# A change to a kernel

A Trainium2 kernel in raw Bass. Each change is traced through the code before it is run; then its result is given, and at the end why.

## The inputs

From the reference program:

~~~python
D_MODEL = 1024
BATCH = 1
SEQ = 512
DEPTH = 1
DEC_BATCH = 8
DEC_SEQ = 4
PAST_LEN = 256
PAGE_SIZE = 128
RET_HEADS = 4
RET_DK = 128
RET_DV = 128
RET_WIDTH = RET_HEADS * RET_DV
RET_CHUNK = 128
MOBA_HEADS = 8
MOBA_DH = 64
MOBA_WIDTH = MOBA_HEADS * MOBA_DH
MOBA_BLOCK = 256
MOBA_TOPK = 3
MOBA_QBLOCK = 128
N_GROUPS = 4
EXPERTS_PER_GROUP = 8
N_EXPERTS = N_GROUPS * EXPERTS_PER_GROUP
EXPERT_TOPK = 2
EXPERT_HIDDEN = 128
ALPHA = (2 * DEPTH) ** 0.25
BETA = (8 * DEPTH) ** -0.25
LN_EPS = 1e-5
W_IN = 4 * RET_WIDTH + 3 * MOBA_WIDTH + 2 * D_MODEL
kernel_name = "hybrid_retention_moba_hmoe_step"
F32 = jnp.float32
~~~

The reference program's inputs, by name, type and shape:

~~~text
x_prompt: float32 [1, 512, 1024]
x_sample: float32 [8, 4, 1024]
cache_k: float32 [1, 20, 128, 8, 64]
cache_v: float32 [1, 20, 128, 8, 64]
state_ret: float32 [1, 8, 4, 128, 128]
page_table: int32 [8, 2]
w_in: float32 [1, 1024, 5632]
b_merge: float32 [1, 2048]
gn_g: float32 [1, 512]
w_br_ret: float32 [1, 512, 1024]
w_br_moba: float32 [1, 512, 1024]
w_out: float32 [1, 1024, 1024]
ln1_g: float32 [1, 1024]
ln1_b: float32 [1, 1024]
w_router_group: float32 [1, 1024, 4]
b_router_group: float32 [1, 4]
w_router_expert: float32 [1, 4, 1024, 8]
b_router_expert: float32 [1, 4, 8]
w_exp_gate: float32 [1, 32, 1024, 128]
w_exp_up: float32 [1, 32, 1024, 128]
w_exp_down: float32 [1, 32, 128, 1024]
ln2_g: float32 [1, 1024]
ln2_b: float32 [1, 1024]
~~~

## The kernel

This version passes the check below. Parts that the changes do not touch are left out, as marked.

~~~python
from contextlib import ExitStack
import numpy as np
import concourse.bass as bass
from concourse import mybir
F32 = mybir.dt.float32
F32R = mybir.dt.float32r
I32 = mybir.dt.int32
U32 = mybir.dt.uint32
ALU = mybir.AluOpType
ACT = mybir.ActivationFunctionType
AX = mybir.AxisListType.X
P = 128
D = 1024
KD = D // P
NP, NS = 512, 32
T = NP + NS
HALF = T // 2
# ... lines 18 to 21 left out
RH, MH, DH = 4, 8, 64
G = 512
NE, NG, EPG = 32, 4, 8
# ... lines 25 to 44 left out
CO = {}
_o = 0
for _n, _w in _CW:
    CO[_n] = (_o, _w)
# ... lines 49 to 96 left out
        self.eng, self.sem, self.n = eng, sem, 0
# ... lines 98 to 105 left out
def hybrid_step(nc, xT_d, x_d, w_tiles, w_out_d, w_router, b_router, b_merge, gn_g, ln1_g, ln1_b, ln2_g, ln2_b,
# ... lines 107 to 109 left out
    with ExitStack() as ctx:
        def sb(name, shape, dt=F32):
            return ctx.enter_context(nc.sbuf_tensor(name, shape, dt))
        def sem(name):
            return ctx.enter_context(nc.semaphore(name))
        OM, TM = 0, 2560
        XT = TM + 5 * 2560
        FM = XT + KD * T
        RING = 5120
        EW = 3 * D
        ARENA = RING + 8 * EW
        WO = RING
        assert FM + 16 * T <= ARENA and WO + 10 * D <= XT
        def under(pad, tensors):
            with ExitStack() as here:
                if pad:
                    here.enter_context(nc.sbuf_tensor(f"pad_{tensors[0][0]}", [P, pad], F32))
                return [here.enter_context(nc.sbuf_tensor(n, shape, F32R)) for n, shape in tensors]
        w_hi1, w_lo1 = under(0, [("w_hi1", [P, D]), ("w_lo1", [P, D])])
        o_r, = under(FM, [("o_parts", [P, 16, T])])
        M_LO, R_LO, M_HI, R_HI = 0, 4, 8, 12
        m_lo, = under(XT, [("merged_lo", [P, KD, T])])
        wo_early, = under(WO, [("w_out_early", [P, 5, 2, D])])
        arena = sb("arena", [P, ARENA])
        def tile3(base, a, b, rows=P):
            return arena[0:rows, base:base + a * b].rearrange("p (a b) -> p a b", a=a)
# ... lines 136 to 140 left out
        x_tm = tile3(0, TT, D)
        def expert(s):
            if s >= 8:
                return (cst[:, P:P + EW], scratch[:, 2048:2048 + EW],
# ... lines 145 to 147 left out
        xa_hi, xa_lo = under(0, [("xa_hi", [P, KD, T]), ("xa_lo", [P, KD, T])])
        wo_late, m_hi = under(0, [("w_out_late", [P, 3, 2, D]), ("merged_hi", [P, 2, KD, P])])
        work = sb("work", [P, 2 * KD * T])
        def wo_part(k, lo):
            return wo_early[:, k, lo, :] if k < 5 else wo_late[:, k - 5, lo, :]
        def wo_raw(k):
            return arena[:, WO + (2 * k + 1) * D:WO + (2 * k + 2) * D] if k < 5 else work[:, (2 * k - 9) * D:(2 * k - 8) * D]
        merged = tile3(XT, KD, T)
        kv_s = tile3(XT, 4, 1024)
        rst = arena[:, XT + 4096:XT + 4352].rearrange("p (u v) -> p u v", u=2)
# ... lines 158 to 162 left out
        picked = arena[:, RING:RING + 2 * TT * D].rearrange("p (t c n) -> p t c n", t=TT, c=2)
        dg = work[:, 0:1024].rearrange("p (c t n) -> p c t n", c=2, t=4)
        dgs = work[0:NS, 8192:8192 + 2 * NS].rearrange("p (c n) -> p c n", c=2)
# ... lines 166 to 177 stand in the diff
        sd = scratch[:, 2560:3840]
        qbd = scratch[:, 3840:4864].rearrange("p (c q) -> p c q", c=4)
        qds = scratch[:, 4864:4992].rearrange("p (h q) -> p h q", h=RH)
        sds = scratch[:, 4992:5120].rearrange("p (h q) -> p h q", h=RH)
# ... lines 182 to 187 left out
        kd4, rv4, rg4, xs = (arena[:, spare + n * P:spare + (n + 1) * P] for n in range(4))
        pt_n = tile3(spare + 512, 3, P)
        oTs = tile3(spare + 896, 4, NS)
# ... lines 191 to 198 stand in the diff
        logs = scratch[:, 2048:2048 + TT * 36].rearrange("p (t n) -> p t n", t=TT)
        rtr = scratch[:, 2304:5120]
        oh_lo = work[:, 0:2 * TT * P].rearrange("p (n q) -> p n q", n=2 * TT)
# ... lines 202 to 220 left out
        ps = ctx.enter_context(nc.psum_tensor("ps", [P, 8, 512], F32))
        def C(name, rows=P):
            o, w = CO[name]
            return cst[0:rows, o:o + w]
# ... lines 225 to 230 left out
        s_cst = sem("constants_loaded")
        s_pt = sem("page_table_loaded")
        s_kp = sem("key_pages_loaded")
        s_vp = sem("value_pages_loaded")
        s_mv = sem("sample_rows_moved")
        s_idle = sem("idle_written")
        s_rst = sem("head_state_stored")
        s_st = sem("states_loaded")
        s_sto = sem("states_stored")
        s_proj = sem("proj_done")
        s_pev = sem("proj_evacuated")
        s_tr = sem("group_transposed")
        s_trd = sem("token_major_written")
# ... lines 244 to 256 left out
        s_spl = sem("gate_and_branch_weights_split")
        s_tile = sem("gate_and_branch_tiles_done")
# ... lines 259 to 262 left out
        s_s = sem("scores_ready")
        s_su = sem("scores_used")
# ... lines 265 to 268 left out
        s_o = sem("products_ready")
# ... lines 270 to 275 left out
        s_cgs = sem("gates_ready")
        s_cb = sem("branches_done")
        s_cbu = sem("branches_used")
        s_mg = sem("merged_ready")
# ... lines 280 to 336 left out
        lohi = sb("lohi", [P, 2, 2, TT], I32)
        def moba(p):
# ... lines 339 to 360 stand in the diff
            return {jb: n for n, jb in enumerate([jb for k, jb in ORDER if k == kind])}
        S_IDX, T_IDX, O_IDX = places("S"), places("T"), places("O")
        nS, nT, nO = len(S_IDX), len(T_IDX), len(O_IDX)
        EXP_IDX = {jb: n for n, jb in enumerate([jb for k, jb in ORDER if k == "S" and jb[0] in ("moba", "samp")])}
        def used(jb):
            return S_IDX[jb] + 1
        def turns_done(jb):
            return T_IDX[jb] + 1
        def done(*jb):
            return O_IDX[jb] + 1
        def logit(u, qb):
            return lg_m[:, u, L_OFF[qb]:L_OFF[qb] + P * (qb + 1)]
        def probs_t(u, kb):
# ... lines 374 to 381 stand in the diff
            return 6 + O_IDX[jb] % 2
        TILES = [("a", 0), ("b", 0), ("a", 1), ("b", 1)]
        for _n in range(KD):
# ... lines 385 to 390 stand in the diff
        def pair_slots(n):
            return 2 * n % SLOTS, (2 * n + 1) % SLOTS
        def wd(s, half):
            return expert(s)[:, 2 * D + half * 512:2 * D + (half + 1) * 512]
        @block.sync
        def _(sp):
# ... lines 397 to 443 left out
            def store_states(g):
                sp.wait_ge(s_su, used(("skv", g, 3)))
                sp.dma_start(sto[:, 4 * g:4 * g + 4], st.rearrange("k (b h) v -> k b h v", b=4)).then_inc(s_sto, 16)
            rpv = ret_prompt.rearrange("d b h k v -> (d b h) k v")
            def store_head(h):
                sp.wait_ge(s_ou, done("rets", h))
                sp.dma_start(rpv[h], rst[:, h % 2]).then_inc(s_rst, 16)
            def load_tile(m):
                kind, n = TILES[m]
                sp.dma_start(w_ring[:, m % 4, :], w_tile(TILE_AT[kind][n])).then_inc(s_w[m % 4], 16)
            sp.wait_ge(s_kst, 32)
            load_states(0)
# ... lines 456 to 463 left out
            sp.wait_ge(s_s, used(("samp", 0)))
# ... lines 465 to 470 left out
            sp.wait_ge(s_o, done("sampv", 0))
            key_pages(1)
            store_head(2)
            sp.wait_ge(s_s, used(("samp", 1)))
# ... lines 475 to 477 left out
            sp.wait_ge(s_su, used(("moba", 3, 1, 3)))
# ... lines 479 to 482 left out
            for m in range(4, 3 * KD):
                sp.wait_ge(s_spl, m - 3)
# ... lines 485 to 490 left out
            sp.wait_ge(s_tile, M_OF[("b", KD - 1)] + 1)
            for k in range(5, KD):
                load_wo(k)
            sp.wait_ge(s_tile, 3 * KD)
# ... lines 495 to 497 left out
            sp.wait_ge(s_mg, 10)
            sp.dma_start(ln_g, ln1_g.partition_broadcast(P)).then_inc(s_ln1, 16)
            sp.dma_start(ln_b, ln1_b.partition_broadcast(P)).then_inc(s_ln1, 16)
            GU = 2 * D
            def load_parts(s, rows):
                sp.dma_start(expert(s)[:, 0:GU], rows[:, 0:GU]).then_inc(s_e[s], 16)
                sp.dma_start(expert(s)[:, GU:EW], rows[:, GU:EW]).then_inc(s_ed[s], 16)
# ... lines 505 to 507 left out
            for t in range(TT):
                sp.wait_ge(s_x1, t + 1)
                rows = P if t < 4 else NS
                sp.dma_start(x1_d[t * P:t * P + rows], x_tm[0:rows, t, :]).then_inc(s_x1s, 16)
# ... lines 512 to 550 left out
                sp.wait_ge(s_fin, t + 1)
                sp.dma_start(y_prompt[0, t * P:(t + 1) * P, :], x_tm[:, t, :]).then_inc(s_out, 16)
            sp.wait_ge(s_finl, 1)
            sp.dma_start(y_sample.rearrange("b l n -> (b l) n"), x_tm[0:NS, 4, :]).then_inc(s_out, 16)
            sp.wait_ge(s_sto, 32)
            sp.wait_ge(s_x1s, 16 * TT)
            sp.wait_ge(s_rst, 64)
            sp.wait_ge(s_out, 16 * (2 + TT))
        @block.tensor
        def _(pe):
            mm = nc.tensor.matmul
            def tr(out, in_, rows):
                return nc.tensor.transpose(out, in_, ident[0:rows, 0:rows])
            def split_products(out, b, k_w, x_hi, x_lo, k_x, cols, start, stop):
                w = slice(k_w * P, (k_w + 1) * P)
                mm(out, w_hi[b][:, w], x_hi[:, k_x, cols], start=start, stop=False)
                mm(out, w_hi[b][:, w], x_lo[:, k_x, cols], start=False, stop=False)
                return mm(out, w_lo[b][:, w], x_hi[:, k_x, cols], start=False, stop=stop)
            def project_split(b, bank, half, x_hi, x_lo, first=False):
                for k in range(KD):
                    if first and k % (KD // XQ) == 0:
                        pe.wait_ge(s_xs, k // (KD // XQ) + 1)
                    m = split_products(ps[:, bank, 0:HALF], b, k, x_hi, x_lo, k,
                                       slice(half * HALF, (half + 1) * HALF), k == 0, k == KD - 1)
                return m
            pe.sem_inc(s_tr, 2)
            pe.sem_inc(s_gu, 1)
            def group(i, token_major):
                for j in range(4):
# ... lines 580 to 582 left out
                    project_split(j % 2, 2 * (j % 2), 0, xa_hi, xa_lo, first=j == 0 and token_major)
                    project_split(j % 2, 2 * (j % 2) + 1, 1, xa_hi, xa_lo).then_inc(s_proj, 1)
# ... lines 585 to 602 left out
            pe.wait_ge(s_trd, 22)
            pe.wait_ge(s_fmc, 10)
            pe.wait_ge(s_cst, 16)
# ... lines 606 to 612 stand in the diff
                        m = mm(ps[0:NS, b, h * NS:(h + 1) * NS], fm[:, 4 * FM_OF[RK] + h, NP:T],
                               fm[:, 4 * FM_OF[RQ] + h, NP:T], start=True, stop=True)
                elif jb[0] == "moba":
                    _, p, u, qb = jb
                    rows = slice(u * DH, (u + 1) * DH)
                    m = mm(ps[:, b, 0:P * (qb + 1)], fm[rows, 4 * FM_OF[MQ] + p, qb * P:(qb + 1) * P],
                           fm[rows, 4 * FM_OF[MK] + p, 0:P * (qb + 1)], start=True, stop=True)
                elif jb[0] == "ret":
                    _, h, kb = jb
                    m = mm(ps[:, b, 0:NP - kb * P], fm[:, 4 * FM_OF[RK] + h, kb * P:(kb + 1) * P],
                           fm[:, 4 * FM_OF[RQ] + h, kb * P:NP], start=True, stop=True)
                elif jb[0] == "samp":
# ... lines 625 to 628 left out
                    for c in range(4):
                        for s in range(4):
                            mm(ps[NS * s:NS * (s + 1), b, past], qbd[:, c, (4 * g + s) * NS:(4 * g + s + 1) * NS],
                               kv_s[:, s, c * PAST:(c + 1) * PAST], start=c == 0, stop=c == 3, skip_group_check=True)
                    for c in range(4):
                        m = mm(ps[:, b, new], qbd[:, c, 4 * g * NS:4 * (g + 1) * NS],
                               fm[:, 4 * FM_OF[MK] + c, NP:T], start=c == 0, stop=c == 3, skip_group_check=True)
                else:
                    _, g, h = jb
                    rows = slice(h * NS, (h + 1) * NS)
# ... lines 639 to 641 left out
                    m = mm(ps[:, b, :], kd4[rows, :], vm[rows, :, :].rearrange("p s v -> p (s v)"),
                           start=True, stop=True)
                m.then_inc(s_s, 1)
            def turns(jb):
# ... lines 646 to 649 left out
                if jb[0] == "moba":
                    _, p, u, kb = jb
                    if kb == 0:
                        pe.wait_ge(s_pn, 8 * p + 4 * u + 4)
                    for qb in range(kb, 4):
                        m = tr(ps[:, b, (qb - kb) * P:(qb - kb + 1) * P], logit(u, qb)[:, kb * P:(kb + 1) * P], P)
                else:
                    g = jb[1]
                    new, past = new_past(g)
                    pe.wait_ge(s_exp, EXP_IDX[("samp", g)] + 1)
# ... lines 660 to 663 left out
            def products(jb):
# ... lines 665 to 668 left out
                if jb[0] == "pv":
                    p = jb[1]
                    for kb in range(4):
                        pe.wait_ge(s_tu, turns_done(("moba", p, 1, kb)))
                        for u in range(2):
                            m = mm(ps[u * DH:(u + 1) * DH, b, kb * P:NP], mv_t[:, kb, (2 * p + u) * DH:(2 * p + u + 1) * DH],
                                   probs_t(u, kb), start=kb == 0, stop=kb == 3, skip_group_check=True)
                elif jb[0] == "reto":
                    h = jb[1]
                    pe.wait_ge(s_su, used(("ret", h, 3)))
                    for qb in range(4):
                        for kb in range(qb + 1):
                            o = KT_OFF[kb] + (qb - kb) * P
                            m = mm(ps[:, b, qb * P:(qb + 1) * P], sd[:, o:o + P], rv_t[:, kb, h * P:(h + 1) * P],
                                   start=kb == 0, stop=kb == qb)
                elif jb[0] == "rets":
                    h = jb[1]
                    pe.wait_ge(s_kdec, 1)
                    for kb in range(4):
                        m = mm(ps[:, b, 0:P], rk_t[:, kb, h * P:(h + 1) * P], rv_t[:, kb, h * P:(h + 1) * P],
                               start=kb == 0, stop=kb == 3)
                elif jb[0] == "cross":
                    g = jb[1]
                    if g == 0:
                        pe.wait_ge(s_su, used(("inner",)))
                        for h in range(RH):
                            mm(ps[h * NS:(h + 1) * NS, b, 0:P], sds[0:NS, h, :], rv_t[0:NS, 4, h * P:(h + 1) * P],
# ... lines 696 to 698 left out
                    for s in range(4):
                        for h in range(RH):
                            m = mm(ps[h * NS:(h + 1) * NS, b, 0:P], qm[:, s, h, :], st[:, 4 * s + h, :],
                                   start=g == 1 and s == 0, stop=s == 3, skip_group_check=True)
                elif jb[0] == "sampv":
                    g = jb[1]
                    pe.wait_ge(s_tu, turns_done(("samp", g)))
                    pe.wait_ge(s_vp, 128 * (g + 1))
                    for pg in range(NPG):
                        for s in range(4):
                            mm(ps[NS * s:NS * (s + 1), b, :], pt_n[:, pg, NS * s:NS * (s + 1)],
                               kv_s[:, s, pg * 512:(pg + 1) * 512], start=pg == 0, stop=False, skip_group_check=True)
                    m = mm(ps[:, b, :], pt_n[0:NS, 2, :], mv_t[0:NS, 4, :], start=False, stop=True, skip_group_check=True)
                else:
                    g = jb[1]
                    pe.wait_ge(s_ou, done("sampv", g))
                    for c in range(4):
                        m = mm(ps[:, b, c * 16:(c + 1) * 16], om_s[:, c * P:(c + 1) * P], C("fold"), start=True, stop=True)
                m.then_inc(s_o, 1)
# ... lines 718 to 730 stand in the diff
                elif kind == "T":
                    turns(jb)
                elif kind == "O":
                    products(jb)
                elif kind == "G":
# ... lines 736 to 749 left out
            def branches(m):
                n = TILES[m][1]
                pe.wait_ge(s_spl, m + 1)
# ... lines 753 to 756 left out
                for br_, (hi, lo) in enumerate(((R_HI, R_LO), (M_HI, M_LO))):
                    for half in range(2):
                        cols = slice(half * HALF, (half + 1) * HALF)
# ... lines 760 to 770 stand in the diff
                    gate(m)
            def turn_x1(t):
                r = P if t < 4 else NS
# ... lines 774 to 778 left out
            def router(t):
                r = P if t < 4 else NS
                pe.wait_ge(s_x1c, t + 1)
                for k in range(KD):
                    m = mm(ps[0:r, 6, t * 36:(t + 1) * 36], x1T[:, t % 2, k, 0:r], wr[:, k, :],
# ... lines 784 to 786 left out
            pe.wait_ge(s_cgs, 16)
            pe.wait_ge(s_cbu, 9)
            for t in range(TT):
# ... lines 790 to 792 left out
                for half in range(2):
                    out, cols = ps[0:r, 2 * (t % 2) + half, :], slice(half * 512, (half + 1) * 512)
                    for k in range(KD):
                        if t == 0 and half == 0:
                            if k == 0:
                                pe.wait_ge(s_ml, 1)
                            elif k == KD - 1:
# ... lines 800 to 802 left out
                        elif half == 0 and k == 0:
                            pe.wait_ge(s_ml, t + 2)
                        hi, lo = m_hi[:, t % 2, k, 0:r], m_lo[:, k, t * P:t * P + r]
                        mm(out, hi, wo_part(k, 0)[:, cols], start=k == 0, stop=False)
                        mm(out, hi, wo_part(k, 1)[:, cols], start=False, stop=False)
                        m = mm(out, lo, wo_part(k, 0)[:, cols], start=False, stop=k == KD - 1)
# ... lines 809 to 818 left out
            sel = rtr[:, 0:TT * NE].rearrange("p (t e) -> p t e", t=TT)
            rank_of = ps[:, 7, 0:(TT + 1) * NE].rearrange("p (t e) -> p t e", t=TT + 1)
            mm(rank_of[:, 0], C("before"), sel[:, 0], start=True, stop=True)
            for s in range(TT):
                mm(rank_of[:, s + 1:TT + 1], C("ones"), sel[:, s:s + 1].to_broadcast([P, TT - s, NE]),
# ... lines 824 to 894 left out
            for t in range(TT):
# ... lines 896 to 902 left out
                for half in range(2):
                    cols = slice(half * 512, (half + 1) * 512)
# ... lines 905 to 909 left out
        def _(act):
            A = nc.scalar.activation
# ... lines 912 to 916 left out
            act.dma_start(bm[:], b_merge).then_inc(s_par, 16)
# ... lines 918 to 921 left out
            def to_stage(i, copied):
                for j in range(4):
# ... lines 924 to 928 left out
                    A(stage[:, j % 2].rearrange("p (h c) -> p h c", h=2), ps[:, 2 * (j % 2):2 * (j % 2) + 2, 0:HALF],
# ... lines 930 to 936 left out
            A(rg_t[:, 0:4, :], rg_t[:, 0:4, :], ACT.Silu)
            A(rg_t[0:NS, 4, :], rg_t[0:NS, 4, :], ACT.Silu).then_inc(s_sig, 1)
            for g in (MQ, RQ):
                for j in range(4):
                    act.wait_ge(s_proj, 4 * g + j + 1)
                    A(fm[:, 4 * FM_OF[g] + j, :].rearrange("p (h c) -> p h c", h=2),
                      ps[:, 2 * (j % 2):2 * (j % 2) + 2, 0:HALF], ACT.Identity,
# ... lines 944 to 946 left out
            def biases(p):
                if p == 0:
                    act.wait_ge(s_sp, 27)
                else:
                    act.wait_ge(s_su, used(("moba", p - 1, 1, 3)))
                for u in range(2):
                    m = A(bt[:, u], C("dist"), ACT.Identity, scale=SLOPES[2 * p + u])
                m.then_inc(s_bt, 1)
            def probs(jb):
                act.wait_ge(s_su, used(jb))
                if jb[0] == "moba":
                    _, p, u, qb = jb
                    l, at = logit(u, qb), 4 * u + qb
                    A(l, l, ACT.Exp, bias=nmax[:, at:at + 1], scale=-1.0, accum_out=ssum[:, at:at + 1]).then_inc(s_exp, 1)
                else:
                    A(lg_s[:], lg_s[:], ACT.Exp, bias=nmax_s, scale=-1.0, accum_out=ssum_s).then_inc(s_exp, 1)
            def copy_probs(jb):
                act.wait_ge(s_t, turns_done(jb))
                b = t_bank(T_IDX[jb])
                if jb[0] == "moba":
                    _, p, u, kb = jb
                    if p > 0:
                        act.wait_ge(s_o, done("pv", p - 1))
                    A(probs_t(u, kb), ps[:, b, 0:NP - kb * P], ACT.Identity).then_inc(s_tu, 1)
                else:
                    if jb[1] > 0:
# ... lines 973 to 978 stand in the diff
                    probs(jb)
                elif kind == "B" and jb[0] < 4:
                    biases(jb[0])
                elif kind == "T":
                    copy_probs(jb)
                elif kind == "O" and jb[0] == "pv":
                    act.wait_ge(s_o, O_IDX[jb] + 1)
                    A(o_r[:, M_HI + jb[1], 0:NP], ps[:, o_bank(jb), :], ACT.Identity).then_inc(s_ohm, 1)
                elif kind == "O" and jb == ("sel", 1):
# ... lines 988 to 1004 stand in the diff
                cols = slice(t * P, (t + 1) * P) if t < 4 else slice(NP, T)
# ... lines 1006 to 1013 stand in the diff
            def merged_high(t, k0=0, k1=KD):
                r = P if t < 4 else NS
# ... lines 1016 to 1022 stand in the diff
                    wo_high((m - 11) // 2)
            for k in range(5, KD):
                wo_high(k)
            act.wait_ge(s_mg, KD - 1 + 2)
            merged_high(0, 0, KD - 1)
            act.wait_ge(s_mg, KD + 2)
            merged_high(0, KD - 1, KD)
            merged_high(1)
            def std(n, r):
                act.wait_ge(s_var, n + 1)
                A(lsd[0:r, n:n + 1], lmv[0:r, n % 2, 1:2], ACT.Sqrt, bias=C("eps", r)).then_inc(s_std, 1)
            for t in range(TT):
# ... lines 1035 to 1037 left out
                std(t, r)
# ... lines 1039 to 1041 left out
                for q in range(2):
                    m = A(x1T[:, t % 2, 4 * q:4 * q + 4, 0:r],
# ... lines 1044 to 1046 left out
            A(dgl, dgl, ACT.Exp).then_inc(s_gexp, 1)
            act.wait_ge(s_gexp_i, 2)
            A(dm, dm, ACT.Exp).then_inc(s_gexp, 1)
            act.wait_ge(s_idx, 1)
            for c in range(2):
                A(dgs[:, c], ident[0:NS, 0:NS], ACT.Identity, scale=wts[0:NS, c, 4:5])
            A(scaled_id, ident, ACT.Identity, scale=ALPHA).then_inc(s_dg, 1)
            def copy_tokens(n, u):
# ... lines 1055 to 1057 left out
                for q in range(2):
                    m = A(xgT[:, u, 4 * q:4 * q + 4, :], ps[:, q, :].rearrange("p (c n) -> p c n", c=4), ACT.Identity)
                m.then_inc(s_xc, 1)
            def silu(n, u):
                act.wait_ge(s_gu, n + 2)
                A(sg[:, u], ps[:, 2 + u, 0:P], ACT.Silu).then_inc(s_sl, 1)
            def copy_hidden(n, u):
                act.wait_ge(s_ht, n + 1)
                A(hidT[:, u], ps[:, 2 + u, 2 * P:3 * P], ACT.Identity).then_inc(s_hc, 1)
# ... lines 1067 to 1076 left out
            A(yo[:, 1, 512:1024], ps[:, 7, :], ACT.Identity).then_inc(s_yl, 1)
# ... lines 1078 to 1088 left out
            for t in range(TT):
                std(TT + t, P if t < 4 else NS)
                if t < 4:
                    act.wait_ge(s_cen, t + 1)
                    act.wait_ge(s_rs, t + 1)
                    A(x_tm[:, t, :], x_tm[:, t, :], ACT.Identity, scale=lsd[:, TT + t:TT + t + 1]).then_inc(s_nrm, 1)
        @block.gpsimd
        def _(pool):
            pv = nc.gpsimd
# ... lines 1098 to 1119 left out
            pv.tensor_tensor(rg_t[0:NS, 4, :], rg_t[0:NS, 4, :], gng[0:NS], ALU.mult).then_inc(s_rg, 1)
# ... lines 1121 to 1143 left out
            pool.wait_ge(s_o, done("cross", 0))
            pool.wait_ge(s_s, used(("skv", 0, 3)))
# ... lines 1146 to 1148 left out
            def gather(dst, at, done):
                pv.indirect_dma_start(dst, None, x1_d, bass.IndirectOffsetOnAxis(at.bitcast(U32), 0),
                                      bounds_check=T - 1, oob_is_err=False).then_inc(done, 16)
            def scatter(at, src, done):
                pv.indirect_dma_start(rows_d, bass.IndirectOffsetOnAxis(at.bitcast(U32), 0), src, None,
                                      bounds_check=ROWS - 1, oob_is_err=False).then_inc(done, 16)
# ... lines 1155 to 1171 left out
            with pool.If(nov > 0):
                with pool.Fori(0, nov) as i:
# ... lines 1174 to 1177 left out
                    pv.tensor_tensor(idle[:], C("eps"), C("eps"), ALU.add).then_inc(s_idle, 1)
# ... lines 1179 to 1181 left out
                    pv.tensor_tensor(idle[:], C("eps"), C("eps"), ALU.add).then_inc(s_idle, 1)
# ... lines 1183 to 1185 left out
                    pv.tensor_tensor(idle[:], C("eps"), C("eps"), ALU.add).then_inc(s_ovd, 1)
            for t in range(TT - 1):
                pool.wait_ge(s_nrm, t + 1)
                pv.tensor_tensor(x_tm[:, t, :], x_tm[:, t, :], ln_b, ALU.add).then_inc(s_fin, 1)
        @block.vector
        def _(dve):
# ... lines 1192 to 1194 left out
            dve.sem_inc(s_mg, 2)
# ... lines 1196 to 1198 left out
            def split_weights(b, j, loaded, split_before, done):
                dve.wait_ge(s_w[j], loaded)
                v.tensor_copy(w_hi[b][:], w_ring[:, j, :]).then_inc(s_hi, 1)
                dve.wait_ge(s_hi, split_before + 1)
                v.tensor_tensor(w_lo[b][:], w_ring[:, j, :], w_hi[b][:].bitcast(F32), ALU.subtract).then_inc(done, 1)
# ... lines 1204 to 1227 left out
            def scores(jb):
                bank = s_bank(jb)
                dve.wait_ge(s_s, used(jb))
# ... lines 1231 to 1233 left out
                elif jb[0] == "moba":
                    _, p, u, qb = jb
                    w, at = P * (qb + 1), 4 * u + qb
                    if p > 0:
                        dve.wait_ge(s_t, turns_done(("moba", p - 1, u, 3)))
# ... lines 1239 to 1241 left out
                elif jb[0] == "samp":
                    g = jb[1]
                    if g > 0:
                        dve.wait_ge(s_t, turns_done(("samp", 0)))
                    m = v.tensor_tensor_reduce(lg_s[:], ps[:, bank, 0:NS + PAST], C("sbias")[:, NS * g:NS * g + NS + PAST],
                                               -1.0, BIG, ALU.add, ALU.min, nmax_s)
                elif jb[0] == "ret":
                    _, h, kb = jb
                    w = NP - kb * P
                    if h > 0:
                        dve.wait_ge(s_o, done("reto", h - 1))
                    m = v.tensor_tensor(sd[:, KT_OFF[kb]:KT_OFF[kb] + w], ps[:, bank, 0:w],
                                        C("decay").rearrange("p (h n) -> p h n", h=RH)[:, h, 0:w], ALU.mult)
                else:
                    _, g, h = jb
                    dve.wait_ge(s_o, done("cross", g))
# ... lines 1258 to 1260 left out
                m.then_inc(s_su, 1)
            def invert(jb):
                if jb[0] == "moba":
                    _, p, u = jb
                    dve.wait_ge(s_exp, EXP_IDX[("moba", p, u, 3)] + 1)
# ... lines 1266 to 1272 left out
            def products(jb):
                bank = o_bank(jb)
                dve.wait_ge(s_o, O_IDX[jb] + 1)
                if jb[0] == "pv":
                    p = jb[1]
                    dve.wait_ge(s_ohm, p + 1)
                    m = v.tensor_tensor(o_r[:, M_LO + p, 0:NP], ps[:, bank, :], o_r[:, M_HI + p, 0:NP].bitcast(F32),
                                        ALU.subtract)
                elif jb[0] == "reto":
                    h = jb[1]
                    v.tensor_copy(rk_t[:, 0:4, h * P:(h + 1) * P], ps[:, bank, :].rearrange("p (t n) -> p t n", t=4))
                    for qb in range(4):
                        m = v.bn_stats(gstat[:, 4 * h + qb, :], ps[:, bank, qb * P:(qb + 1) * P])
                elif jb[0] == "rets":
                    h = jb[1]
                    if h >= 2:
                        dve.wait_ge(s_rst, 16 * (h - 1))
                    m = v.tensor_copy(rst[:, h % 2], ps[:, bank, 0:P])
                elif jb[0] == "cross":
                    if jb[1] == 0:
                        m = v.tensor_copy(xs, ps[:, bank, 0:P])
                    else:
                        m = v.tensor_tensor(xs, xs, ps[:, bank, 0:P], ALU.add)
                elif jb[0] == "sampv":
                    if jb[1] > 0:
                        dve.wait_ge(s_o, done("sel", 0))
# ... lines 1299 to 1305 left out
                if jb[0] == "reto":
                    dve.wait_ge(s_ou, done(*jb))
# ... lines 1308 to 1311 left out
                elif jb == ("cross", 1):
                    dve.wait_ge(s_ou, done(*jb))
                    ch.link(v.bn_stats(gstat[:, 4 * RH, :], xs))
                    v.bn_aggr(gmv[:, 4 * RH, :], gstat[:, 4 * RH, :])
            def norm_rows():
# ... lines 1317 to 1325 left out
                    v.tensor_tensor(rg_t[:, t, :], rg_t[:, t, :], rk_t[:, t, :], ALU.mult).then_inc(s_gn, 1)
                n = 4 * RH
                ch.link(v.tensor_scalar(xs, xs, gmv[:, n, 0:1], gstd[:, n:n + 1], ALU.subtract, ALU.mult))
# ... lines 1329 to 1341 stand in the diff
                elif kind == "R":
                    invert(jb)
                elif kind == "O":
                    products(jb)
                elif (kind, jb) == ("N", ("rows",)):
# ... lines 1347 to 1353 stand in the diff
                cols = slice(t * P, (t + 1) * P) if t < 4 else slice(NP, T)
                if t == 2:
# ... lines 1356 to 1362 stand in the diff
            def merge(n):
                dve.wait_ge(s_cgs, 2 * n + 2)
                dve.wait_ge(s_tile, M_OF[("r", n)] + 1)
                mg = merged[:, n, :].rearrange("p (h c) -> p h c", h=2)
                tb = t_b.rearrange("p (h c) -> p h c", h=2)
                g = gate_s[:, n % 2].rearrange("p m (h c) -> p m h c", h=2)
                dve.wait_ge(s_mg, n + 2)
                v.tensor_tensor(mg, g[:, 0], ps[:, 4:6, 0:HALF], ALU.mult)
                v.tensor_tensor(tb, g[:, 1], ps[:, 6:8, 0:HALF], ALU.mult).then_inc(s_cbu, 1)
                dve.wait_ge(s_cbu, n + 2)
                v.tensor_tensor(mg, mg, tb, ALU.add).then_inc(s_mg, 1)
# ... lines 1374 to 1376 left out
            def merged_low(t, n, k0=0, k1=KD):
                cols = slice(t * P, t * P + (P if t < 4 else NS))
# ... lines 1379 to 1385 stand in the diff
                if 13 <= m <= 21 and m % 2 == 1:
                    wo_low((m - 13) // 2)
# ... lines 1388 to 1422 left out
            def tmp(o, *shape):
# ... lines 1424 to 1427 left out
                elif len(shape) == 3:
                    a = a.rearrange("p (a b c) -> p a b c", a=shape[0], b=shape[1])
                return a
            sel = tmp(0, TT, NE)
# ... lines 1432 to 1473 left out
            tt_(sel, s1.rearrange(flat), s2.rearrange(flat), ALU.add).then_inc(s_msk, 1)
# ... lines 1475 to 1581 left out
            def centre(t):
# ... lines 1583 to 1585 left out
                for q in range(2):
                    cols = slice(q * 512, (q + 1) * 512)
# ... lines 1588 to 1653 left out
~~~

## The check

Each version is built for the chip and then run in the instruction-level simulator with its race detector on. The run must end, and the outputs must be finite and agree with the reference within bounds. A version can fail by a data race, a semaphore race, a deadlock, NaN or inf, wrong values, a read of memory that it has not written, or a refusal by the build. The simulator fills memory that was never written with NaN and refuses most reads of bytes that still belong to an earlier tile.

## Change 1, to the kernel above

~~~diff
--- before.py
+++ after.py
@@ -166,12 +166,13 @@
         scaled_id = work[:, 8256:8256 + P]
         w_ring = sb("w_ring", [P, 4, D])
         xg = [work[:, 0:1024], work[:, 1024:2048], w_ring[:, 3, :], work[:, 7168:8192]]
+        w_hi2, w_lo2 = under(CO["decay"][0], [("w_hi2", [P, D]), ("w_lo2", [P, D])])
         cst = sb("cst", [P, NCONST])
         wr = sb("wr", [P, KD, NG + NE])
         br = sb("br", [P, NG + NE])
         bm = sb("bm", [P, 16])
         w_hi0, w_lo0 = under(3072, [("w_hi0", [P, D]), ("w_lo0", [P, D])])
-        w_hi, w_lo = [w_hi0, w_hi1], [w_lo0, w_lo1]
+        w_hi, w_lo = [w_hi0, w_hi1, w_hi2], [w_lo0, w_lo1, w_lo2]
         scratch = sb("scratch", [P, 5120])
         small = sb("small", [P, 2, 9])
         lg_m = scratch[:, 0:2560].rearrange("p (u n) -> p u n", u=2)
@@ -191,8 +192,8 @@
         lg_s = sb("lg_s", [P, NS + PAST])
         gng = arena[:, 2048:2048 + G]
         stage = scratch[:, 0:1088].rearrange("p (u t) -> p u t", u=2)
-        gate_s = scratch[:, 0:2176].rearrange("p (u m t) -> p u m t", u=2, m=2)
-        t_b = scratch[:, 2176:2720]
+        gate_s = scratch[:, 2560:4736].rearrange("p (u m t) -> p u m t", u=2, m=2)
+        t_b = scratch[:, 0:544]
         x1T = scratch[:, 3072:5120].rearrange("p (u k t) -> p u k t", u=2, k=KD)
         ln_g = scratch[:, 0:1024]
         ln_b = scratch[:, 1024:2048]
@@ -339,22 +340,26 @@
             return [("S", ("moba", p, u, qb)) for qb in range(4) for u in range(2)] + [("B", (p + 1,))]
         def ret(h):
             return [("S", ("ret", h, kb)) for kb in range(4)]
-        def turned(p):
-            return [("T", ("moba", p, u, kb)) for u in range(2) for kb in range(4)]
         def inv(p):
             return [("R", ("moba", p, u)) for u in range(2)]
         def skv(g):
             return [("S", ("skv", g, h)) for h in range(RH)]
         def O(*jb):
             return [("O", jb)]
-        ORDER = ([("S", ("inner",))] + moba(0) + [("S", ("samp", 0))] + O("cross", 0) + inv(0) + skv(0)
-                 + [("R", ("samp", 0))] + turned(0)
-                 + moba(1) + ret(0) + O("pv", 0) + O("rets", 0) + inv(1) + [("T", ("samp", 0))] + O("reto", 0)
-                 + ret(1) + O("sampv", 0) + O("rets", 1) + turned(1) + O("sel", 0) + O("reto", 1)
-                 + moba(2) + ret(2) + O("pv", 1) + [("S", ("samp", 1))] + O("rets", 2) + inv(2) + O("cross", 1)
-                 + O("reto", 2) + ret(3) + [("R", ("samp", 1))] + turned(2) + O("rets", 3) + skv(1) + O("reto", 3)
-                 + moba(3) + O("pv", 2) + [("T", ("samp", 1)), ("N", ("std",)), ("W", (0,))] + inv(3) + O("sampv", 1)
-                 + [("N", ("rows",))] + turned(3) + O("sel", 1) + [("G", (0,))] + O("pv", 3))
+        def turned(p, u):
+            return [("T", ("moba", p, u, kb)) for kb in range(4)]
+        def fill(m):
+            return [("G", (m,))]
+        def fill_weights(m):
+            return [("W", (m,))]
+        ORDER = ([("S", ("inner",))] + moba(0) + [("S", ("samp", 0))] + O("cross", 0) + ret(0) + inv(0) + O("rets", 0)
+                 + turned(0, 0) + skv(0) + O("reto", 0) + turned(0, 1) + [("R", ("samp", 0))]
+                 + moba(1) + ret(1) + O("pv", 0) + [("T", ("samp", 0))] + O("rets", 1) + O("sampv", 0) + inv(1)
+                 + O("reto", 1) + turned(1, 0) + ret(2) + O("sel", 0) + turned(1, 1) + O("rets", 2) + O("reto", 2)
+                 + moba(2) + ret(3) + O("pv", 1) + [("S", ("samp", 1))] + O("rets", 3) + inv(2) + O("reto", 3)
+                 + turned(2, 0) + O("cross", 1) + skv(1) + turned(2, 1) + [("R", ("samp", 1))] + fill_weights(0)
+                 + moba(3) + O("pv", 2) + [("T", ("samp", 1)), ("N", ("std",))] + fill(0) + inv(3) + O("sampv", 1)
+                 + turned(3, 0) + fill_weights(1) + [("N", ("rows",))] + turned(3, 1) + fill(1) + O("sel", 1) + O("pv", 3))
         KT_OFF = [0, 512, 896, 1152]
         L_OFF = [0, 128, 384, 768]
         def places(kind):
@@ -374,8 +379,9 @@
             return pt[:, u, KT_OFF[kb]:KT_OFF[kb] + NP - kb * P]
         def new_past(g):
             return (slice(0, NS), slice(NS, NS + PAST)) if g == 0 else (slice(PAST, PAST + NS), slice(0, PAST))
+        LATE = S_IDX[("moba", 3, 0, 0)]
         def s_bank(jb):
-            return S_IDX[jb] % 4
+            return S_IDX[jb] % (4 if S_IDX[jb] < LATE else 2)
         def t_bank(n):
             return 4 + n % 2
         def o_bank(jb):
@@ -385,6 +391,10 @@
             TILES += [("r", _n)] + ([("a", _n + 2), ("b", _n + 2)] if _n + 2 < KD else [])
         TILE_AT = {"a": [28 + n for n in range(KD)], "b": [36 + 2 * n for n in range(KD)],
                    "r": [37 + 2 * n for n in range(KD)]}
+        def w_buf(m):
+            return 2 if m == 0 or m % 2 == 1 else 1
+        def g_bank(m):
+            return 2 if m < 2 or TILES[m][0] == "b" else 0
         M_OF = {tile: m for m, tile in enumerate(TILES)}
         def wgu(s, k):
             return expert(s)[:, 2 * k * P:2 * (k + 1) * P]
@@ -606,7 +616,9 @@
             def scores(jb):
                 k = S_IDX[jb]
                 b = s_bank(jb)
-                if k >= 4:
+                if k >= LATE:
+                    pe.wait_ge(s_su, k - 1)
+                elif k >= 4:
                     pe.wait_ge(s_su, k - 3)
                 if jb[0] == "inner":
                     for h in range(RH):
@@ -718,13 +730,17 @@
             def gate(m):
                 kind, n = TILES[m]
                 pe.wait_ge(s_spl, m + 1)
-                if m < 2:
+                if m == 0:
+                    pe.wait_ge(s_su, LATE)
+                elif m == 1:
+                    pe.wait_ge(s_cgs, 1)
+                elif m == 2:
                     pe.wait_ge(s_su, nS)
                 else:
                     pe.wait_ge(s_cgs, 2 * n - 1 if kind == "a" else 2 * n)
-                b = 0 if kind == "a" else 2
-                project_split(m % 2, b, 0, xa_hi, xa_lo)
-                project_split(m % 2, b + 1, 1, xa_hi, xa_lo).then_inc(s_tile, 1)
+                b = g_bank(m)
+                project_split(w_buf(m), b, 0, xa_hi, xa_lo)
+                project_split(w_buf(m), b + 1, 1, xa_hi, xa_lo).then_inc(s_tile, 1)
             for kind, jb in ORDER:
                 if kind == "S":
                     scores(jb)
@@ -760,11 +776,11 @@
                         for k in range(4):
                             w = slice((4 * br_ + k) * P, (4 * br_ + k + 1) * P)
                             out = ps[:, 4 + 2 * br_ + half, 0:HALF]
-                            mm(out, w_hi[m % 2][:, w], o_r[:, hi + k, cols], start=k == 0, stop=False)
-                            mm(out, w_hi[m % 2][:, w], o_r[:, lo + k, cols], start=False, stop=False)
-                            x = mm(out, w_lo[m % 2][:, w], o_r[:, hi + k, cols], start=False, stop=k == 3)
+                            mm(out, w_hi[w_buf(m)][:, w], o_r[:, hi + k, cols], start=k == 0, stop=False)
+                            mm(out, w_hi[w_buf(m)][:, w], o_r[:, lo + k, cols], start=False, stop=False)
+                            x = mm(out, w_lo[w_buf(m)][:, w], o_r[:, hi + k, cols], start=False, stop=k == 3)
                 x.then_inc(s_tile, 1)
-            for m in range(1, 3 * KD):
+            for m in range(2, 3 * KD):
                 if TILES[m][0] == "r":
                     branches(m)
                 else:
@@ -973,6 +989,16 @@
                         act.wait_ge(s_o, done("sampv", 0))
                     A(pt_n[:, 0:2, :].rearrange("p k q -> p (k q)"), ps[:, b, 0:2 * P], ACT.Identity)
                     A(pt_n[0:NS, 2, :], ps[0:NS, b, 2 * P:3 * P], ACT.Identity).then_inc(s_tu, 1)
+            def gate_values(m):
+                kind, n = TILES[m]
+                u = 0 if kind == "a" else 1
+                act.wait_ge(s_tile, m + 1)
+                if m == 0:
+                    act.wait_ge(s_o, done("reto", 3))
+                if n >= 2:
+                    act.wait_ge(s_mg, 2 + n - 1)
+                A(gate_s[:, n % 2, u].rearrange("p (h c) -> p h c", h=2), ps[:, g_bank(m):g_bank(m) + 2, 0:HALF], ACT.Sigmoid,
+                  bias=bm[:, 8 * u + n:8 * u + n + 1]).then_inc(s_cgs, 1)
             biases(0)
             for kind, jb in ORDER:
                 if kind == "S" and jb[0] in ("moba", "samp"):
@@ -988,17 +1014,11 @@
                     act.wait_ge(s_ou, done("sel", 1))
                     act.wait_ge(s_qs, 1)
                     A(o_r[:, M_HI:M_HI + 4, NP:T], oTs, ACT.Identity).then_inc(s_otc, 1)
+                elif kind == "G":
+                    gate_values(jb[0])
                 elif (kind, jb) == ("N", ("std",)):
                     act.wait_ge(s_gst, 1)
                     A(gstd[:], gmv[:, :, 1], ACT.Sqrt, bias=C("eps")).then_inc(s_gsq, 1)
-            def gate_values(m):
-                kind, n = TILES[m]
-                u = 0 if kind == "a" else 1
-                act.wait_ge(s_tile, m + 1)
-                if n >= 2:
-                    act.wait_ge(s_mg, 2 + n - 1)
-                A(gate_s[:, n % 2, u].rearrange("p (h c) -> p h c", h=2), ps[:, 2 * u:2 * u + 2, 0:HALF], ACT.Sigmoid,
-                  bias=bm[:, 8 * u + n:8 * u + n + 1]).then_inc(s_cgs, 1)
             for t in range(TT):
                 act.wait_ge(s_ot, t + 1)
                 b = t_bank(nT + t)
@@ -1006,8 +1026,6 @@
                 r = P if t < 4 else NS
                 A(o_r[:, R_HI:R_HI + 4, cols], ps[:, b, 0:4 * r].rearrange("p (c n) -> p c n", c=4), ACT.Identity
                   ).then_inc(s_otc, 1)
-                if t == 0:
-                    gate_values(0)
             def wo_high(k):
                 act.wait_ge(s_wo[k], 16)
                 A(wo_part(k, 0), wo_raw(k), ACT.Identity).then_inc(s_woh, 1)
@@ -1016,7 +1034,7 @@
                 if t >= 2:
                     act.wait_ge(s_y, t - 1)
                 A(m_hi[:, t % 2, k0:k1, 0:r], merged[:, k0:k1, t * P:t * P + r], ACT.Identity).then_inc(s_mh, 1)
-            for m in range(1, 3 * KD):
+            for m in range(2, 3 * KD):
                 if TILES[m][0] != "r":
                     gate_values(m)
                 if 11 <= m <= 19 and m % 2 == 1:
@@ -1329,13 +1347,14 @@
                 v.tensor_tensor(xs, xs, rg4, ALU.mult).then_inc(s_gn, 1)
             def split_tile(m):
                 if m == 0:
-                    dve.wait_ge(s_o, max(done("reto", 3), done("cross", 1)))
-                    dve.wait_ge(s_s, used(("samp", 1)))
+                    dve.wait_ge(s_su, used(("ret", 3, 3)))
                 elif m == 1:
+                    dve.wait_ge(s_tile, 1)
+                elif m == 2:
                     dve.wait_ge(s_o, done("pv", 3))
                 else:
                     dve.wait_ge(s_tile, m - 1)
-                split_weights(m % 2, m % 4, 16 * (8 + m // 4), 28 + m, s_spl)
+                split_weights(w_buf(m), m % 4, 16 * (8 + m // 4), 28 + m, s_spl)
             for kind, jb in ORDER:
                 if kind == "S":
                     scores(jb)
@@ -1347,7 +1366,7 @@
                     norm_rows()
                 elif kind == "W":
                     split_tile(jb[0])
-            split_tile(1)
+            split_tile(2)
             for t in range(TT):
                 r = P if t < 4 else NS
                 b = t_bank(nT + t)
@@ -1356,7 +1375,7 @@
                     dve.wait_ge(s_otc, 1)
                     v.tensor_tensor(o_r[:, M_LO:M_LO + 4, NP:T], oTs, o_r[:, M_HI:M_HI + 4, NP:T].bitcast(F32),
                                     ALU.subtract).then_inc(s_olo, 1)
-                    split_tile(2)
+                    split_tile(3)
                 dve.wait_ge(s_otc, t + 2)
                 v.tensor_tensor(o_r[:, R_LO:R_LO + 4, cols], ps[:, b, 0:4 * r].rearrange("p (c n) -> p c n", c=4),
                                 o_r[:, R_HI:R_HI + 4, cols].bitcast(F32), ALU.subtract).then_inc(s_olo, 1)
@@ -1379,7 +1398,7 @@
                 dve.wait_ge(s_mh, n)
                 v.tensor_tensor(m_lo[:, k0:k1, cols], merged[:, k0:k1, cols],
                                 m_hi[:, t % 2, k0:k1, 0:P if t < 4 else NS].bitcast(F32), ALU.subtract).then_inc(s_ml, 1)
-            for m in range(3, 3 * KD):
+            for m in range(4, 3 * KD):
                 split_tile(m)
                 if TILES[m - 2][0] == "r":
                     merge(TILES[m - 2][1])
~~~

### Trace

1. Hunks in order.
- New `w_hi2, w_lo2` laid under `cst` at `CO["decay"][0]`; `w_hi`, `w_lo` become three long.
- `gate_s` moves to scratch 2560:4736, `t_b` to scratch 0:544.
- ORDER is rebuilt, `turned` is split by u, and G and W entries are moved for m = 0 and added for m = 1.
- `LATE`; `s_bank` uses two banks from LATE on.
- `w_buf`, `g_bank`.
- PE `scores`, `gate`, `branches`: waits and buffers; tail loop from 2.
- ACT: `gate_values` moved up, called from ORDER, with a wait on `s_o`; tail loop from 2.
- DVE: `split_tile` waits and buffers; calls for 2 and 3, tail from 4.

2. Placement of w_hi2. `under(pad, ...)` releases its space, then `cst` is allocated at the same base, so the pair covers 2048 columns from decay. `C("decay").rearrange("p (h n) -> p h n", h=RH)[:, h, 0:w]` with w up to 512 makes decay at least 2048 wide. No other constant is hit. The last decay read is S ("ret",3,3) on DVE. `dve.wait_ge(s_su, used(("ret", 3, 3)))` waits for that instruction to finish. Expert loads into `cst[:, P:P+EW]` follow `sp.wait_ge(s_tile, 3 * KD)` on sync. This closes.

3. Score banks. S entries: 1 inner + 32 moba + 2 samp + 16 ret + 8 skv = 59, so LATE = 51.
- k = 51: bank 1, wait `s_su` 50. Earlier bank 1 user is 49, consumed at 50.
- k = 52: bank 0, wait 51, earlier user 48.
- k = 53: wait 52, earlier user 51.
- k = 58: bank 0, wait 57, earlier user 56.
Each closes.

4. Gate banks. G(0) uses banks 2 and 3 after `s_su` ≥ 51; their last scores are 50 and 47. G(1) reuses 2 and 3 after `s_cgs` 1. Tile 2 (a,1) takes 0 and 1 after `s_su` 59. Tile 3 (b,1) takes 2 and 3 after `s_cgs` 2. Tile 5 (a,2) waits 3, tile 6 (b,2) waits 4: both match evacuation order a0, b0, a1, b1. Banks 4 to 7 stay with turns and products. No bank conflict.

5. Weight buffers. `w_buf` for m = 0, 1, 2, 3, 4, 5 is 2, 2, 1, 2, 1, 2.
- Split 1 waits `s_tile` 1.
- Split 2 writes `w_hi1` at arena 0:2048, over token-major rows that pv and sampv read; it waits `done("pv", 3)`, the last O entry.
- Split 3 waits `s_tile` 2 (tile 1 done); split 4 waits 3 (tile 2 done); split 23 waits 22 (tile 21 done).
`s_hi` still counts 28+m in order. This closes.

6. Scratch. `gate_s` a0 is 2560:3104 and b0 is 3104:3648, both inside sd 2560:3840. The last sd reads are reto 3; `if m == 0: act.wait_ge(s_o, done("reto", 3))` covers a0, and ACT order covers b0. a1 at 3648:4192 and b1 at 4192:4736 touch qbd, read by samp 1; tiles 2 and 3 complete after it on PE. `t_b` at 0:544 lies on lg_m, whose last reads are turns of moba 3; merge(0) waits for tile 4, later on PE. Does the `ln_g` load at 0:1024 hit `t_b`? `s_mg` starts at 2 and reaches 10 only after merge 7's add, which is the last read; the load waits `s_mg` 10. Closed.

7. Reordered reads and writes of shared tiles.
- ret(h) comes after reto(h-1) for h = 1, 2, 3, so `done("reto", h - 1)` can be met.
- rets(h) precedes reto(h) for every h, so `rk_t` is read before reto evacuation overwrites it.
- ret(p) and moba(p) both precede pv(p), so `o_r` slots laid over `fm` are written after the score reads of that index, whichever group lies there.
- moba(p) follows both halves of turned(p-1); cross precedes skv for g = 0 and 1; sel 0 precedes sampv 1.
All close.

8. Do the new fills deadlock? PE: moba(3), pv 2, T samp 1, G(0), sampv 1, turned(3,0), turned(3,1), G(1), sel 1, pv 3. G(0) needs `s_spl` 1 from W(0), which DVE meets before moba(3). ACT G(0) needs tile 0 and reto 3. DVE inv(3), which turned(3,0) needs, sits before W(1), and of PE and ACT W(1) needs only `s_tile` 1. G(1) needs `s_spl` 2 and `s_cgs` 1. In the tail, split 6 waits `s_tile` 5, then merge(0) runs; ACT's a2 waits `s_mg` 3, which merge(0) gives, and PE's r1 waits `s_spl` 8, which split 7 gives after `s_tile` 6. No cycle among these three queues.

9. Sync is unchanged. It waits samp 0, sampv 0, then `key_pages(1)` and `store_head(2)`, samp 1, then `s_su` used(("moba",3,1,3)). rets 2 on DVE needs `s_rst` 16 and rets 3 needs 32; sampv 0 precedes rets 2, and samp 1 needs only `key_pages(1)`, issued before `store_head(2)`. No cycle shows.

10. W(0) now comes before moba(3) on DVE and waits `dve.wait_ge(s_w[j], loaded)`, slot 0 at 128. If `load_tile(0)` stood after the sync wait on ("moba",3,1,3), DVE would wait for a load that waits for DVE. The lines that issue tiles 0 to 3 are left out. A hint: `biases(0)` waits `s_sp` 27, the count at which ring slot 2 (tile 26) is free, which would fit `bt` in that slot and tile 2's load held behind moba 3. That remains inference; tile 0's place is open.

11. rets 0 now precedes skv 0, and PE waits `s_kdec` 1. The gpsimd stream waits for skv 0's last score late in its left-out stretch; whether the decay is written before that wait is not printed. The decay lines plausibly come earlier, and nothing printed contradicts it.

12. Does ACT read `bm` before it lands, now that gate 0 is earlier? `act.dma_start(bm[:], ...)` increments `s_par`. The old text between the ORDER loop and `gate_values(0)` has no `s_par` wait, so its wait belongs to earlier left-out lines, still ahead of the new call. Sigmoid with a [P,1] bias and PSUM input is a legal ACT operand form.

13. Weighing. Every printed bank, buffer and scratch reuse closes with an explicit wait. The riskiest new access is the write of `w_hi2` over decay, closed by `dve.wait_ge(s_su, used(("ret", 3, 3)))`. The main residue is a hang at W(0) if tile 0's load is behind moba 3, then the `s_kdec` order; neither shows in printed lines. The forecast is a pass, with deadlock as the alternative.

Verdict before the run: it passes the check (chance of passing: 66 in 100).

### Result

The version failed with a semaphore race.

~~~text
SemaphoreRace: DVE (I-5390) waits for semaphore $116 head_state_stored >= 16, which can be met by SP (I-406) (incremented it to 16) and also by SP (I-408) (incremented it to 32): on hardware the wait may pass after either.
~~~

## Trying a fix

The DVE line in the message is `dve.wait_ge(s_rst, 16 * (h - 1))` in `rets` for h = 2, so 16. The SP increments to 16 and 32 come likely from `store_head(0)` and `store_head(1)`: head 2 is stored only after this evacuation. Both stores may be in flight, and store 1 is ordered neither after the wait nor after store 0, so its increments can fill the count while store 0 still reads `rst[:, 0]`. Change 1's ORDER moved `rets` 2 before `samp` 1; likely the key-page wait there, on loads issued after both stores, had ordered them. Head 3 has the same slip: stores 0 and 2 could meet its 32. Waiting for 32 at head 2 counts both stores and holds `store_head(2)` behind them, closing both places and keeping the new ORDER.

~~~diff
--- before.py
+++ after.py
@@ -1305,5 +1305,5 @@
                     h = jb[1]
                     if h >= 2:
-                        dve.wait_ge(s_rst, 16 * (h - 1))
+                        dve.wait_ge(s_rst, 32)
                     m = v.tensor_copy(rst[:, h % 2], ps[:, bank, 0:P])
                 elif jb[0] == "cross":
~~~

Only stores 0 and 1 can precede the head 2 wait, so 32 needs both in full. Store 2 follows that wait, and store 3 follows head 3, whose 32 is already met. No deadlock is expected, since `store_head(1)` needs only `rets` 1, earlier on DVE, and likely sits before the `sampv` 0 wait on sync. The larger risk is a fault the first one hid, such as the open place of tile 0's load before `W` 0. Chance of passing: 66 in 100.

The patched version passed the check.

The run confirms that counting both early stores before `rets` 2 is enough for the check; it was not run on a chip. It cures the fault but adds order: `rets` 2 writes `rst[:, 0]` and need not wait for store 1, so that overlap is given up. A semaphore for each half of `rst` would keep it. The places of stores 0 and 1 and the key-page order were guesses at left-out lines. The claim that head 3 has the same slip does not hold if that key-page order is right: in the new ORDER `("samp", 1)` still precedes `rets` 3, and `key_pages(1)` is issued before `store_head(2)`, so the same wait would put stores 0 and 1 before head 3's wait. The message names only the wait for 16, and no run tested head 3 alone.

## Why change 1 failed

The rule is in the message and in the Trainium skill's DMA page: with two DMAs in flight on one semaphore, a count of 16 can mix both, so a buffer may be overwritten while it is still being stored. The waits on `s_rst` also stand in the passing kernel; what protected them there was likely the place of `("samp", 1)`, though the lines that would show it are left out. A run on a chip could store wrong state (not run).

The trace in hindsight. Step 9 went wrong. It noted "rets 2 on DVE needs `s_rst` 16 and rets 3 needs 32" and tested this only for a cycle, not for which stores can make up each count. Step 7 listed the reordered pairs but missed that `("samp", 1)` moved from before rets 2 to after it. Step 13's "Every printed bank, buffer and scratch reuse closes with an explicit wait" fails for `rst`.

Step 5 likely misplaces `w_hi1`: columns 0:2048 lie below `TM` = 2560, where by its name the token-major region begins, though the lines that place `mv_t` are left out. The wait on `done("pv", 3)`, the last O entry, still stands.

The doubts in steps 10 and 11 are not faults that stop the patched version: it leaves W(0), the place of rets 0 and `s_kdec` alone, and it passed.

To carry over. When jobs are reordered, check every wait on a semaphore that several DMAs raise: the next DMA's increment must be ordered after the wait or after the increments that the wait counts, or an earlier wait must already imply the count, and a moved job may have carried that order.
